# A change to a kernel

A Trainium2 kernel in raw Bass. Each change is traced through the code before it is run; then its result is given, and at the end why.

## The inputs

From the reference program:

~~~python
D_MODEL = 1024
BATCH = 1
SEQ = 256
DEPTH = 2
DEC_BATCH = 8
DEC_SEQ = 4
PAST_LEN = 256
PAGE_SIZE = 128
POOL_WIDTH = D_MODEL // 4
POOL_WINDOWS = (2, 4, 8, 16)
POOL_GROUPS = len(POOL_WINDOWS)
POOL_GROUP_WIDTH = POOL_WIDTH // POOL_GROUPS
POOL_BUF = max(POOL_WINDOWS) - 1
CONV_WIDTH = D_MODEL // 4
CONV_K = 31
CONV_BUF = CONV_K - 1
ATT_HEADS = 4
ATT_HEAD_DIM = D_MODEL // 8
ATT_WIDTH = ATT_HEADS * ATT_HEAD_DIM
ROT_DIM = ATT_HEAD_DIM // 4
ROPE_THETA = 500000.0
MOBA_BLOCK = 256
MOBA_TOPK = 3
MOBA_QUERY_ROWS = 128
MIX_WIDTH = POOL_WIDTH + CONV_WIDTH + ATT_WIDTH
IN_WIDTH = POOL_WIDTH + 2 * CONV_WIDTH + 3 * ATT_WIDTH
N_MEM = 256
MEM_HEADS = 4
MEM_HEAD_DIM = D_MODEL // MEM_HEADS
D_FF = ((8 * D_MODEL // 3 + 127) // 128) * 128
EPS = 1e-6
kernel_name = 'hybrid_pool_conv_moba_decoder_step'
~~~

The reference program's inputs, by name, type and shape:

~~~text
x_prompt: float32 [1, 256, 1024]
x_sample: float32 [8, 4, 1024]
cache_att_k: float32 [2, 20, 128, 4, 128]
cache_att_v: float32 [2, 20, 128, 4, 128]
cache_mem_k: float32 [2, 8, 256, 4, 256]
cache_mem_v: float32 [2, 8, 256, 4, 256]
state_pool: float32 [2, 8, 15, 256]
state_conv: float32 [2, 8, 30, 256]
page_table: int32 [8, 2]
mem_prompt: float32 [1, 256, 1024]
ln_ffn1: float32 [2, 1024]
w_ffn1_in: float32 [2, 1024, 5632]
w_ffn1_out: float32 [2, 2816, 1024]
ln_mix: float32 [2, 1024]
w_in: float32 [2, 1024, 2304]
pool_w: float32 [2, 4, 64, 64]
pool_scale: float32 [2, 256]
conv_dw_w: float32 [2, 31, 256]
conv_dw_b: float32 [2, 256]
conv_ln_g: float32 [2, 256]
conv_ln_b: float32 [2, 256]
conv_pw_w: float32 [2, 256, 256]
conv_pw_b: float32 [2, 256]
att_q_norm: float32 [2, 128]
att_k_norm: float32 [2, 128]
w_out: float32 [2, 1024, 1024]
ln_cross: float32 [2, 1024]
ln_mem: float32 [2, 1024]
w_cq: float32 [2, 1024, 1024]
w_ckv: float32 [2, 1024, 2048]
cq_norm: float32 [2, 256]
ck_norm: float32 [2, 256]
w_co: float32 [2, 1024, 1024]
ln_ffn2: float32 [2, 1024]
w_ffn2_in: float32 [2, 1024, 5632]
w_ffn2_out: float32 [2, 2816, 1024]
~~~

## The kernel

This version passes the check below. Parts that the changes do not touch are left out, as marked.

~~~python
from contextlib import ExitStack
import numpy as np
import concourse.bass as bass
from concourse import mybir
F32 = mybir.dt.float32
F32R = mybir.dt.float32r
I32 = mybir.dt.int32
ACT = mybir.ActivationFunctionType
ALU = mybir.AluOpType
AX = mybir.AxisListType
P = 128
D_MODEL, SEQ, DEPTH, SAMPLES, NEW, PAST, PAGE = 1024, 256, 2, 8, 4, 256, 128
TS = SAMPLES * NEW
T = SEQ + TS
KD = D_MODEL // P
D_FF = ((8 * D_MODEL // 3 + 127) // 128) * 128
KF = D_FF // P
POOL_W, CONV_W, HEADS, DH = 256, 256, 4, 128
ATT_W = HEADS * DH
WINDOWS = (2, 4, 8, 16)
PBUF, CONV_K = max(WINDOWS) - 1, 31
CBUF = CONV_K - 1
N_MEM, MDH = 256, 256
# ... lines 24 to 29 left out
ROWS = SAMPLES * HEADS * NEW
# ... lines 31 to 39 left out
                  ("conv_dw_b", 2), ("conv_ln_g", 2), ("conv_ln_b", 2), ("conv_pw_b", 2), ("att_q_norm", 1),
                  ("att_k_norm", 1), ("cq_norm", 2), ("conv_dw_w", 2 * CONV_K)):
    PROWS[_name] = (_at, _n)
    _at += _n
N_PROWS = _at
PARAMS_BY_POOL = ("conv_dw_w", "conv_dw_b", "conv_ln_g", "conv_ln_b", "conv_pw_b")
PARAMS_BY_ACT = tuple(_n for _n in PROWS if _n not in PARAMS_BY_POOL)
# ... lines 47 to 53 stand in the diff
WIN_COLUMNS = (1, 2, 3, 4, 5, 6, 0, 7, 8)
UNITS, TURNS = {}, {}
_u = _t = 0
for _name, _nu, _nt in (("f1in", KF, KF), ("f1out", 12, 4), ("win", 9, 0),
                        *((_n, 0, 1) for _n in MIX_ORDER), ("wout", 4, 4),
                        ("cq", 4, 4), ("ckv", 8, 0), *((_n, 0, 1) for _n in CX_ORDER), ("co", 4, 4), ("f2in", KF, KF),
                        ("f2out", 12, 4)):
    if _nu:
        UNITS[_name] = _u
# ... lines 63 to 70 left out
FIRST = 0
UNIT = 2048
OUT_PARTS = (8, 8, KF - 16)
def shape_constants():
# ... lines 75 to 79 left out
    rb, rt = np.arange(ROWS) // NEW % SAMPLES, np.arange(ROWS) % NEW
# ... lines 81 to 101 left out
def trunk_kernel(nc, a, o):
    with ExitStack() as ctx:
# ... lines 104 to 119 left out
        ck_gain = sb("ck_gain", [MDH])
# ... lines 121 to 136 left out
        new_probs_t = at("att_new_probs_t", [ROWS], F32, hl0 + 6144 + 4 * (PAST + TS))
# ... lines 138 to 140 left out
        cx_out_rows = at("cx_out_rows", [MDH], F32, hh0 + 4 * N_MEM)
# ... lines 142 to 195 left out
        mk = az("mk", [2, D_MODEL])
        mv = az("mv", [2, D_MODEL])
        mkt = az("mk_t", [KD, N_MEM])
# ... lines 199 to 201 left out
        G = ctx.enter_context(nc.psum_tensor("pairs", [P, 2, 2, 512], F32))
        M = ctx.enter_context(nc.psum_tensor("fixed", [P, 4, 512], F32))
        SCORES, STAT, OUTS, NEWS = 0, 1, 2, 3
        def sem(name):
            return ctx.enter_context(nc.semaphore(name))
        raw_landed = [sem(f"raw_landed{i}") for i in range(2)]
        hi_ready, lo_ready, unit_used = sem("hi_ready"), sem("lo_ready"), sem("unit_used")
        acc_ready, acc_free = sem("acc_ready"), sem("acc_free")
        ident_landed, const_landed, rows_landed, pages_landed = (sem(n) for n in ("ident_landed", "const_landed", "rows_landed", "pages_landed"))
        mem_turned, mem_taken = sem("mem_turned"), sem("mem_taken")
        act_rows_landed = sem("act_rows_landed")
        mem_landed, x_landed = sem("mem_landed"), sem("x_landed")
        fills_done, start_turned, start_taken = sem("fills_done"), sem("start_turned"), sem("start_taken")
        mem_sq, mem_norm = sem("mem_squared"), sem("mem_normed_s")
        sq_ready, stat_ready, root_ready, h_ready = (sem(n) for n in ("sq_ready", "stat_ready", "root_ready", "h_ready"))
        gate_scaled, silu_ready, g_ready = sem("gate_scaled"), sem("silu_ready"), sem("g_ready")
        x_rounded, m_rounded = sem("x_rounded"), sem("m_rounded")
        gate_ready, zsq_ready, rq_ready, z_normed, z_done = (
            sem(n) for n in ("gate_ready", "zsq_ready", "rq_ready", "z_normed", "z_done"))
        mixer_idle, mixer_params, states_in = sem("mixer_idle"), sem("mixer_params"), sem("states_in")
        tiles_free, out_landed, carry_landed = sem("tiles_free"), sem("out_landed"), sem("carry_landed")
        pooled, fresh_ready = sem("pooled"), sem("fresh_ready")
        kv_landed = [sem(f"kv_landed{i}") for i in range(4)]
        conv_new_done = sem("conv_new_done")
        act_landed = [sem(f"act_landed{i}") for i in range(2)]
        s_rows_out = sem("s_rows_out")
        kt_whole, act_passed, dve_passed = sem("kt_whole"), sem("act_passed"), sem("dve_passed")
        gate_in = sem("gate_in")
        r_ready, pool_in, y_rounded = sem("r_ready"), sem("pool_in"), sem("y_rounded")
        v_used, kt_half, score_done = sem("v_used"), sem("kt_half"), sem("score_done")
        q_diag_ready, news_done, s_bias, s_exp, s_probs, s_turned, s_probs_t = (
            sem(n) for n in ("q_diag_ready", "news_done", "s_bias", "s_exp", "s_probs", "s_turned", "s_probs_t"))
        p_bias, p_exp, p_probs = sem("p_bias"), sem("p_exp"), sem("p_probs")
        conv_done, ln_sum, ln_centred, ln_sq, ln_var, ln_root, ln_out, conv_silu = (
            sem(n) for n in ("conv_done", "ln_sum", "ln_centred", "ln_sq", "ln_var", "ln_root", "ln_out", "conv_silu"))
        y_ready, m_ready, mk_sq, mk_root, mk_ready = (
# ... lines 238 to 244 stand in the diff
        def cc(name, parts=P):
            return const[0:parts, COLS[name][0]:COLS[name][1]]
        ident = cc("ident")
        def par(L, name, k=0):
            r = PROWS[name][0] + k
            return prm_all[:, L, r:r + 1]
# ... lines 251 to 266 left out
        def spread_q(dve, att):
            for d in range(1 if att else 2):
                src = ap(z, (0 if att else d * T) + SEQ, [[NEW, SAMPLES], [T if att else 2 * T, HEADS], [1, NEW]])
                last = dve.tensor_copy(diagonal(d), src)
            last.then_inc(q_diag_ready, 1)
        def spread_p(dve):
            for c in range(2):
                ins = dve.tensor_copy(diagonal(c), M[:, SCORES, c * P:(c + 1) * P].rearrange("p (h b t) -> p b h t", h=HEADS, b=SAMPLES))
# ... lines 275 to 293 left out
        def passed(L, i, t):
            return turn_value(L, i, t) + 2
        def release(u):
            prev = u - 2
            if prev < 0:
                return "turn", -1
            for name in UNITS:
                nu = {"f1out": 12, "f2out": 12}.get(name)
                if nu and UNITS[name] <= prev < UNITS[name] + nu:
                    m, q = divmod(prev - UNITS[name], 3)
                    if q < 2:
                        return "unit", 2 * m + q + (8 if name == "f2out" else 0)
                    return "turn", TURNS[name][m]
            name = [n for n in UNITS if UNITS[n] <= prev and (n.startswith("f") or n in ("win", "wout", "cq", "ckv", "co"))][-1]
            return "turn", TURNS[name][prev - UNITS[name]]
# ... lines 309 to 395 left out
        def _(pool):
# ... lines 397 to 437 left out
            for L in range(DEPTH):
# ... lines 439 to 469 left out
                for b in (2, 3, 6, 7):
# ... lines 471 to 473 left out
                    else:
                        pool.wait_ge(v_used, L * (2 * SAMPLES) + b - 4 + 1)
                    pool.sem_inc(pool_passed, 1)
                    load_pages(pool, L, SAMPLES + b, numbers)
                pool.wait_ge(acc_free, passed(L, 0, TURNS["state_out"][0]))
# ... lines 479 to 488 left out
                for n in range(2 * SAMPLES):
                    b = n - SAMPLES
                    if n < 2:
                        pool.wait_ge(v_used, L * (2 * SAMPLES) + SAMPLES)
                    elif b < 2:
                        pool.wait_ge(acc_ready, passed(L, 0, TURNS["mem_k"][2 * (n - 2) + 1]))
                    elif b < 4:
                        pool.wait_ge(score_done, L * (2 * SAMPLES) + 2 * SAMPLES)
                    else:
                        pool.wait_ge(v_used, L * (2 * SAMPLES) + SAMPLES + b - 4 + 1)
# ... lines 499 to 503 left out
                pool.wait_ge(acc_free, passed(L, 0, TURNS["ckv"][7]))
                pool.dma_start(o["p_mem_k"][L, 0].rearrange("(c p) h d -> p c (h d)", p=P), mk[:, :, :]).then_inc(out_landed, 16)
# ... lines 506 to 510 left out
        def _(act):
            def copy(out, in_):
                return act.activation(out, in_, ACT.Copy)
            def split(L, i, u, base=0):
# ... lines 515 to 517 left out
                if kind == "turn":
                    act.wait_ge(acc_ready, passed(L, i, n_before))
                else:
                    act.wait_ge(unit_used, L * 16 + n_before + 1)
                for half in range(2):
                    s = slice(half * n, half * n + n)
                    copy(w_hi[:, u % 2, s], raw[:, u % 2, s]).then_inc(hi_ready, half_inc(u, half))
            NORMS = ("ln_ffn1", "ln_mix", "ln_cross", "ln_ffn2")
            def norm_in(L, n, m):
                if n == 0 and L == 0:
                    act.wait_ge(start_taken, 6)
                elif n == 0:
                    act.wait_ge(acc_free, passed(L - 1, 0, TURNS["f2out"][m]))
                else:
                    act.wait_ge(acc_free, passed(L, 0, TURNS[("", "f1out", "wout", "co")[n]][m]))
# ... lines 533 to 535 left out
            def norm_root(L, n):
                act.wait_ge(stat_ready, L * 4 + n + 1)
                act.activation(norm_r[:, :], M[:, STAT, 0:T], ACT.Sqrt, bias=eps, scale=1.0 / D_MODEL).then_inc(root_ready, 1)
# ... lines 539 to 572 left out
            for L in range(DEPTH):
# ... lines 574 to 578 left out
                def key_half(L, t, n, out):
                    act.wait_ge(acc_ready, passed(L, 0, t))
                    copy(out, G[:, t % 2, 0, :]).then_inc(kt_half, 1)
                def att_keys(b):
# ... lines 583 to 588 left out
                    act.wait_ge(acc_ready, passed(L, 0, t))
                    act.sem_inc(act_passed, 1)
                    copy(att_kt[:, b % 2, :, :].rearrange("p h c -> p (h c)"), G[:, t % 2, :, :].rearrange("p e c -> p (e c)")).then_inc(kt_whole, 1)
                    load_pages(act, L, b + 2, numbers)
                    act.drain()
                    act.wait_ge(acc_free, passed(L, 0, t - 1))
                    act.sem_inc(acc_free, 1)
# ... lines 596 to 600 left out
                for n in range(9):
# ... lines 602 to 607 left out
                    if 3 <= n <= 6:
                        act.wait_ge(acc_free, passed(L, 0, TURNS["win"][n - 1]))
                        act.activation(qk_squares[:, 2 * n - 6:2 * n - 4, :], z[:, 2 * n - 6:2 * n - 4, :], ACT.Square).then_inc(zsq_ready, 1)
                    if n == 6:
                        t = TURNS["qk_stat"][0]
                        act.wait_ge(acc_ready, passed(L, 0, t))
# ... lines 614 to 630 left out
                act.wait_ge(acc_ready, passed(L, 0, t))
# ... lines 632 to 634 left out
                act.activation(norm_r[:, :], M[:, STAT, 0:T], ACT.Sqrt, bias=eps, scale=1.0 / CONV_W).then_inc(ln_root, 1)
                for b in (4, 5):
                    numbers = page_numbers(act, b)
                    act.wait_ge(v_used, L * (2 * SAMPLES) + b - 4 + 1)
# ... lines 639 to 641 left out
                for c in range(2):
                    last = act.activation(conv_act[:, c, :], conv_acc[:, c, :], ACT.Silu, bias=par(L, "conv_ln_b", c))
                last.then_inc(conv_silu, 1)
                t = TURNS["pw"][0]
                act.wait_ge(acc_ready, passed(L, 0, t))
                for c in range(2):
                    act.activation(y_hi[:, 2 + c, :], G[:, t % 2, c, 0:T], ACT.Identity, bias=par(L, "conv_pw_b", c)).then_inc(y_rounded, 1)
                for n in range(4):
                    split(L, 0, UNITS["wout"] + n + 1)
# ... lines 651 to 657 left out
                    for k in (range(0, 2), range(2, 5), range(5, 8), ())[n]:
                        act.activation(y_hi[:, k, 0:N_MEM], mem_t[:, k, :], ACT.Copy, scale=par(L, "ln_mem", k)).then_inc(m_rounded, 1)
                act.wait_ge(acc_ready, passed(L, 0, TURNS["cq"][3]))
                for j in range(4):
                    act.wait_ge(acc_free, passed(L, 0, TURNS["cq"][j]))
                    act.activation(squares[:, 2 * j:2 * j + 2, :], z[:, 2 * j:2 * j + 2, :], ACT.Square).then_inc(zsq_ready, 1)
                for n in range(4):
# ... lines 665 to 671 stand in the diff
                        t = TURNS["cq_stat"][0]
                        act.wait_ge(acc_ready, passed(L, 0, t))
                        act.activation(cq_rms[0:KD, :], G[0:KD, t % 2, 0, 0:T], ACT.Sqrt, bias=small[0:KD, 0:1], scale=1.0 / MDH).then_inc(rq_ready, 1)
                    for b in (2 * n, 2 * n + 1):
                        for half in range(2):
                            if b >= 2 and half == 0:
# ... lines 678 to 680 left out
                act.activation(sm(40, 8), sm(32, 8), ACT.Sqrt, bias=eps, scale=1.0 / MDH).then_inc(mk_root, 1)
                split(L, 0, UNITS["ckv"] + 5)
                act.wait_ge(s_bias, L * 2 + 2)
                act.activation(cx_sprobs[:, :], M[:, SCORES, 0:N_MEM], ACT.Exp, bias=sm(5), scale=MDH ** -0.5, accum_out=sm(6)).then_inc(s_exp, 1)
                split(L, 0, UNITS["ckv"] + 6)
                split(L, 0, UNITS["ckv"] + 7)
                for j in range(2):
                    t = TURNS["cx_s"][j]
                    act.wait_ge(cx_bias, L * 2 + j + 1)
                    for e in range(2):
                        h = 2 * j + e
                        for c in range(2):
# ... lines 693 to 702 stand in the diff
                         G[:, t % 2, :, :].rearrange("p e (k t) -> p e k t", k=2)).then_inc(cx_hi, 1)
                for n in range(4):
                    split(L, 0, UNITS["co"] + n + 1)
                    if n > 0:
                        norm_in(L, 3, n - 1)
                norm_in(L, 3, 3)
                ffn(L, 1, "f2in", "f2out")
            for m in range(4):
                act.wait_ge(final_turned, m + 1)
                copy(y_rows[0:TS, 2, 2 * m * P:2 * (m + 1) * P], M[0:TS, 2 * (m % 2) + 1, 0:2 * P]).then_inc(sample_rows_ready, 1)
        @block.vector
        def _(dve):
            def tt(out, in0, in1, op):
                return dve.tensor_tensor(out, in0, in1, op)
            def stt(out, in0, scalar, in1, op0, op1):
                return dve.scalar_tensor_tensor(out, in0, scalar, in1, op0, op1)
            def split(L, i, u):
                n = chunks_of(u) * 128
                for half in range(2):
                    s = slice(half * n, half * n + n)
                    dve.wait_ge(hi_ready, half_value(L, i, u, half))
                    tt(w_lo[:, u % 2, s], raw[:, u % 2, s], w_hi[:, u % 2, s].bitcast(F32), ALU.subtract
                       ).then_inc(lo_ready, half_inc(u, half))
            def hi_lo(items, done, first_step=None):
                n = len(items)
                for k in range(n + 2):
                    if k < n and items[k][0] is not None:
                        items[k][0]()
                    if 1 <= k <= n:
                        _, src, hi, lo = items[k - 1]
                        dve.tensor_copy(hi, src)
                    if k >= 2:
                        _, src, hi, lo = items[k - 2]
                        done(tt(lo, src, hi.bitcast(F32), ALU.subtract), k - 2)
# ... lines 737 to 739 left out
            def norm_in(L, n, m):
                for k in (2 * m, 2 * m + 1):
                    dve.wait_ge(x_rounded, L * 32 + 8 * n + k + 1)
                    stt(h_lo[:, k, :], x[:, k, :], par(L, NORMS[n], k), h_hi[:, k, :].bitcast(F32), ALU.mult, ALU.subtract).then_inc(h_ready, 1)
                if m > 0:
                    dve.wait_ge(sq_ready, L * 16 + 4 * n + m + 1)
                    ins = tt(x_squares[:, 0:2, :], x_squares[:, 0:2, :], x_squares[:, 2 * m:2 * m + 2, :], ALU.add)
# ... lines 747 to 754 left out
            def scaled(out, in_):
                return tt(out, in_, ap(norm_r, 0, [[0, 2], [1, T]]), ALU.mult)
            def free(ins):
                return ins.then_inc(acc_free, 1)
            def acc(L, t, i=0):
                dve.wait_ge(acc_ready, passed(L, i, t))
                return G[:, t % 2, :, :]
            def residual(L, t, m, scale):
                pair = acc(L, t)
                free(stt(x[:, 2 * m:2 * m + 2, :], pair[:, :, 0:T], scale, x[:, 2 * m:2 * m + 2, :], ALU.mult, ALU.add))
            def ffn(L, which, fin, fout):
                u0, t0 = UNITS[fin], TURNS[fin][0]
                def pair_in(i):
                    for j in range(2):
# ... lines 769 to 774 left out
                        free(dve.drain())
                        dve.wait_ge(silu_ready, L * (2 * KF) + i * 2 + (which * KF + j + 1))
                        tt(gate_up[:, 1, :], gate_up[:, 0, :], gate_up[:, 1, :], ALU.mult)
                        dve.drain()
                        m = i * 2 + j
                        hi, lo = (g[:, m, :] if i is FIRST else g[:, bass.ds(m, 1), :].rearrange("p o t -> p (o t)") for g in (g_hi, g_lo))
                        dve.tensor_copy(hi, gate_up[:, 1, :])
                        dve.drain()
                        tt(lo, gate_up[:, 1, :], hi.bitcast(F32), ALU.subtract).then_inc(g_ready, 1)
# ... lines 784 to 813 left out
            def memory_taken():
                for n in range(4):
                    dve.wait_ge(mem_turned, n + 1)
                    dve.tensor_copy(mem_t[:, 2 * n:2 * n + 2, :], M[:, n, :].rearrange("p (k t) -> p k t", k=2)).then_inc(mem_taken, 1)
# ... lines 818 to 821 left out
            dve.sem_inc(acc_free, 2)
# ... lines 823 to 835 left out
            for L in range(DEPTH):
# ... lines 837 to 847 left out
                for c in range(2):
# ... lines 849 to 851 left out
                    last = dve.tensor_copy(pool_new(c)[:, :, 0:PBUF], pair[:, 1, 120 * c:120 * c + 120].rearrange("p (b r) -> p b r", b=SAMPLES))
# ... lines 853 to 863 left out
                def win(n, j0=0, j1=0):
# ... lines 865 to 869 left out
                    if n == 8:
                        dve.wait_ge(acc_free, passed(L, 0, TURNS["win"][n] - 1))
# ... lines 872 to 881 left out
                for c in range(2):
                    last = dve.tensor_copy(conv_new(c)[:, :, CBUF:], fresh[:, 2 + c, :].rearrange("p (b t) -> p b t", b=SAMPLES))
                last.then_inc(fresh_ready, 1)
# ... lines 885 to 890 left out
                free(dve.drain())
# ... lines 892 to 899 left out
                for j in range(4):
# ... lines 901 to 903 left out
                    free(dve.drain())
# ... lines 905 to 907 left out
                for place, j in enumerate(ROPE_ORDER):
                    if place == 2:
                        dve.wait_ge(acc_free, passed(L, 0, TURNS["att_k"][0]))
# ... lines 911 to 918 left out
                    tt(turned, turned, rope_tmp[0:ROPE_DIM, :, :], ALU.add).then_inc(z_done, 1)
                    dve.drain()
                spread_q(dve, att=True)
                for j in range(2):
                    if j == 1:
                        dve.wait_ge(acc_free, passed(L, 0, TURNS["att_k"][1]))
# ... lines 925 to 938 left out
                free(scaled(v_t[:, 2:4, :], win(8)[:, :, 0:T]))
                normalise_probs(dve, L, p_exp, L * 16 + 8, probs, (slice(0, P), slice(P, 384)), p_probs)
                dve.wait_ge(acc_free, passed(L, 0, TURNS["att_k"][5]))
                dve.sem_inc(dve_passed, 1)
                for j in range(2):
                    pair = acc(L, TURNS["att_pt"][j])
                    free(dve.tensor_copy(probs_t[:, 2 * j:2 * j + 2, :], pair[:, :, 0:384]))
# ... lines 946 to 949 left out
                dve.tensor_copy(sprobs[:, 0:PAST], M[:, SCORES, 0:PAST])
                tt(sprobs[:, PAST:], M[:, NEWS, 0:TS], cc("own"), ALU.add)
# ... lines 952 to 955 left out
                dve.wait_ge(acc_free, passed(L, 0, TURNS["att_k"][SAMPLES - 1]))
                dve.sem_inc(dve_passed, 1)
                for c in range(3):
# ... lines 959 to 961 left out
                    last = dve.tensor_copy(v_tok[0:n, c, :], pair[0:n, 1, :])
                    free(last)
# ... lines 964 to 969 left out
                for c in range(2):
                    last = stt(conv_acc[:, c, :], M[:, STAT, 0:T], -1.0 / CONV_W, conv_acc[:, c, :], ALU.mult, ALU.add)
                last.then_inc(ln_centred, 1)
                dve.wait_ge(s_turned, L * 2 + 1)
                spread_p(dve)
                dve.tensor_copy(new_probs_t[0:TS, :], M[0:TS, SCORES, PAST:PAST + ROWS]).then_inc(s_probs_t, 1)
                pair = acc(L, TURNS["pool"][0])
                dve.wait_ge(y_rounded, L * 4 + 2)
                for c in range(2):
                    last = stt(y_lo[:, c, :], pair[:, c, 0:T], par(L, "pool_scale", c), y_hi[:, c, :].bitcast(F32), ALU.mult, ALU.subtract
                               ).then_inc(y_ready, 1)
                free(dve.drain())
# ... lines 982 to 984 left out
                free(dve.tensor_copy(pstate[0:CBUF, 1, :], pair[0:CBUF, 1, 256:512]))
# ... lines 986 to 988 left out
                for c in range(2):
                    last = stt(conv_acc[:, c, :], conv_acc[:, c, :], par(L, "conv_ln_g", c), norm_r[:, :], ALU.mult, ALU.mult)
                last.then_inc(ln_out, 1)
                for j in range(2):
# ... lines 993 to 996 left out
                    free(tt(y_lo[:, s, 0:SEQ], pair[:, :, 0:SEQ], y_hi[:, s, 0:SEQ].bitcast(F32), ALU.subtract))
                pair = acc(L, TURNS["pw"][0])
                dve.wait_ge(y_rounded, L * 4 + 4)
                for c in range(2):
                    stt(y_lo[:, 2 + c, :], pair[:, c, 0:T], par(L, "conv_pw_b", c), y_hi[:, 2 + c, :].bitcast(F32), ALU.add, ALU.subtract
                        ).then_inc(y_ready, 1)
                free(dve.drain())
                dve.wait_ge(v_used, L * 16 + 8)
                dve.tensor_copy(att_out_rows[:, :], M[:, OUTS, 0:DH]).then_inc(s_rows_out, 1)
                new = acc(L, TURNS["att_so"][0])[:, 0, 0:ROWS].rearrange("p (h r) -> p h r", h=HEADS)
                hi, lo = y_hi[:, 4:8, SEQ:T], y_lo[:, 4:8, SEQ:T]
                dve.tensor_copy(hi, new)
                dve.drain()
                tt(lo, new, hi.bitcast(F32), ALU.subtract).then_inc(y_ready, 1)
                free(dve.drain())
                for n in range(4):
                    split(L, 0, UNITS["wout"] + n + 1)
                    if n > 0:
                        norm_in(L, 2, n - 1)
                    residual(L, TURNS["wout"][n], n, 1.0)
                norm_in(L, 2, 3)
                for n in range(4):
# ... lines 1019 to 1021 left out
                    for k in (range(0, 2), range(2, 5), range(5, 8), ())[n]:
                        dve.wait_ge(m_rounded, L * 8 + k + 1)
                        stt(y_lo[:, k, 0:N_MEM], mem_t[:, k, :], par(L, "ln_mem", k), y_hi[:, k, 0:N_MEM].bitcast(F32), ALU.mult, ALU.subtract
                            ).then_inc(m_ready, 1)
                    pair = acc(L, TURNS["cq"][n])
                    if n == 0:
                        dve.wait_ge(tiles_free, 2 * L + 1)
                    free(scaled(z[:, 2 * n:2 * n + 2, :], pair[:, :, 0:T]))
# ... lines 1030 to 1037 stand in the diff
                    split(L, 0, UNITS["ckv"] + n + 1)
                    ckv_out(n)
                    if n == 0:
                        dve.wait_ge(rq_ready, L * 2 + 2)
                        acc(L, TURNS["cq_stat"][0])
                        dve.reciprocal(cq_rms[0:KD, :], cq_rms[0:KD, :]).then_inc(r_ready, 1)
                        free(dve.drain())
                    for b in (2 * n, 2 * n + 1):
                        if b == 1:
                            for j in range(2):
                                pair = acc(L, TURNS["cq_root"][j])
                                for e in range(2):
                                    for d in range(2):
                                        k = 4 * j + 2 * e + d
                                        last = stt(z[:, k, :], z[:, k, :], par(L, "cq_norm", d), pair[:, e, 0:T], ALU.mult, ALU.mult)
                                free(last)
# ... lines 1054 to 1056 left out
                        for half in range(2):
# ... lines 1058 to 1061 left out
                            free(dve.tensor_copy(mem_kt[:, b % 2, 4 * half + 2:4 * half + 4, :].rearrange("p h c -> p (h c)"), pair[:, 1, :]))
                split(L, 0, UNITS["ckv"] + 5)
# ... lines 1064 to 1066 left out
                for c in range(2):
                    for h in range(HEADS):
                        s = slice(h * MDH, (h + 1) * MDH)
                        stt(mk[:, c, s], mk[:, c, s], sm(56 + 4 * c + h), ck_gain[:, :], ALU.mult, ALU.mult).then_inc(mk_ready, 1)
                ckv_out(4)
                dve.wait_ge(score_done, L * 16 + 2 * SAMPLES)
                dve.tensor_reduce(sm(64), M[:, SCORES, 0:N_MEM], AX.X, ALU.max, negate=True)
                dve.drain()
                dve.tensor_scalar(sm(5), sm(64), MDH ** -0.5, None, ALU.mult).then_inc(s_bias, 1)
# ... lines 1076 to 1079 left out
                split(L, 0, UNITS["ckv"] + 6)
                ckv_out(5)
                for j in range(2):
                    pair = acc(L, TURNS["mkt"][j])
                    free(dve.tensor_copy(mkt[:, 4 * j:4 * j + 4, :].rearrange("p (e k) t -> p e k t", e=2),
# ... lines 1085 to 1087 left out
                split(L, 0, UNITS["ckv"] + 7)
                ckv_out(6)
                for j in range(2):
                    pair = acc(L, TURNS["cx_s"][j])
# ... lines 1092 to 1094 left out
                    dve.tensor_scalar(sm(16 + 4 * j, 4), sm(72 + 4 * j, 4), MDH ** -0.5, None, ALU.mult).then_inc(cx_bias, 1)
                for j in range(2):
                    dve.wait_ge(p_exp, L * 16 + 8 + 4 * j + 4)
                    free(dve.reciprocal(sm(48 + 4 * j, 4), sm(24 + 4 * j, 4)))
                dve.drain()
                for h in range(HEADS):
                    for c in range(2):
                        s = slice(256 * c, 256 * c + 256)
                        dve.tensor_scalar(cx_probs[:, h, s], cx_probs[:, h, s], sm(48 + 2 * h + c), None, ALU.mult).then_inc(p_probs, 1)
                split(L, 0, UNITS["co"])
                ckv_out(7)
# ... lines 1106 to 1124 stand in the diff
                        norm_in(L, 3, n - 1)
                    residual(L, TURNS["co"][n], n, 1.0)
                norm_in(L, 3, 3)
                dve.sem_inc(mixer_idle, 1)
                dve.wait_ge(tiles_free, 2 * L + 2)
                ffn(L, 1, "f2in", "f2out")
        @block.tensor
        def _(pe):
            def mm(out, lhsT, rhs, start=True, stop=True, **kw):
                return pe.matmul(out, lhsT, rhs, start=start, stop=stop, **kw)
            def take(L, t, i=0):
                pe.wait_ge(acc_free, turn_value(L, i, t))
                return G[:, t % 2, :, :]
            def unit(L, i, u, pair, rhs, first=True, last=True, nk=8, k0=0, tokens=T, wait=None):
                for k in range(nk):
                    if k % (nk // 2) == 0:
                        pe.wait_ge(lo_ready, half_value(L, i, u, k // (nk // 2)) + 4)
                    if wait is not None:
                        wait(k0 + k)
                    r_hi, r_lo = rhs(k0 + k)
                    for m in range(2):
                        s = slice((2 * k + m) * P, (2 * k + m + 1) * P)
                        out = pair[:, m, 0:tokens]
                        mm(out, w_hi[:, u % 2, s], r_hi, first and k == 0, False)
                        mm(out, w_hi[:, u % 2, s], r_lo, False, False)
                        ins = mm(out, w_lo[:, u % 2, s], r_hi, False, last and k == nk - 1)
                return ins.then_inc(acc_ready if last else unit_used, 1)
            def norm(L, n):
                pe.wait_ge(sq_summed, L * 4 + n + 1)
                for k in range(2):
                    ins = mm(M[:, STAT, 0:T], ones[:, :], x_squares[:, k, :], k == 0, k == 1)
# ... lines 1156 to 1160 left out
            def ffn(L, which, n, fin, fout):
                def pair_in(i):
                    for j in range(2):
                        pair = take(L, TURNS[fin][j], i)
                        unit(L, i, UNITS[fin] + j, pair, h, wait=h_wait(L, n))
# ... lines 1166 to 1170 left out
                for m in range(4):
                    pair = take(L, TURNS[fout][m])
                    for q, nk in enumerate(OUT_PARTS):
                        unit(L, 0, UNITS[fout] + 3 * m + q, pair, lambda k: (g_hi[:, k, :], g_lo[:, k, :]),
                                   q == 0, q == 2, nk, 8 * q,
                                   wait=(lambda k: pe.wait_ge(g_ready, L * (2 * KF) + which * KF + k + 1)) if m == 0 else None)
# ... lines 1177 to 1182 left out
            def turn(out, in_, n=P):
                return pe.transpose(out, in_, ident[0:n, 0:n])
            def memory_turn():
                pe.wait_ge(mem_norm, 2)
                for n in range(4):
                    for e in range(2):
                        for c in range(2):
                            ins = turn(M[:, n, 256 * e + P * c:256 * e + P * c + P], rows_in[:, 1, c, (2 * n + e) * P:(2 * n + e + 1) * P])
                    ins.then_inc(mem_turned, 1)
            def final_turn(L, m):
                pe.wait_ge(acc_free, passed(L, 0, TURNS["f2out"][m]))
# ... lines 1194 to 1196 left out
                for c in range(3):
                    n = P if c < 2 else TS
                    for e in range(2):
                        at_e = (c % 2) * 2 * P + e * P
                        ins = turn(M[0:n, 2 * (m % 2) + c // 2, at_e:at_e + P], x[:, 2 * m + e, c * P:c * P + n])
                ins.then_inc(final_turned, 1)
            pe.sem_inc(acc_ready, 2)
            pe.wait_ge(ident_landed, 16)
            pe.wait_ge(x_landed, 32)
            for n in range(6):
                if n >= 4:
                    pe.wait_ge(start_taken, n - 3)
                if n == 4:
                    for k in range(KD):
                        ins = turn(M[:, n % 4, k * TS:(k + 1) * TS], x_sample_rows[:, k * P:(k + 1) * P], TS)
# ... lines 1212 to 1224 left out
            for L in range(DEPTH):
# ... lines 1226 to 1233 left out
                ins.then_inc(acc_ready, 1)
                def win(n):
                    pair = take(L, TURNS["win"][n])
                    unit(L, 0, UNITS["win"] + n, pair, h, wait=h_wait(L, 1))
# ... lines 1238 to 1245 left out
                def att_turned(b):
# ... lines 1247 to 1252 left out
                    ins.then_inc(acc_ready, 1)
# ... lines 1254 to 1263 left out
                ins.then_inc(acc_ready, 1)
                win(6)
                pe.wait_ge(r_ready, L * 2 + 1)
                for j in range(4):
# ... lines 1268 to 1270 left out
                    ins.then_inc(acc_ready, 1)
                win(7)
                for place, j in enumerate(ROPE_ORDER):
# ... lines 1274 to 1277 left out
                    ins.then_inc(acc_ready, 1)
                    if place == 1:
                        att_turned(0)
                for j in range(2):
# ... lines 1282 to 1289 left out
                    ins.then_inc(acc_ready, 1)
# ... lines 1291 to 1296 left out
                for j in range(2):
                    pair = take(L, TURNS["att_pt"][j])
                    pe.wait_ge(p_probs, L * 16 + 4 * j + 4)
                    for e in range(2):
                        hd = 2 * j + e
                        turn(pair[:, e, 0:P], probs[:, hd, 0:P])
                        turn(pair[:, e, P:2 * P], probs[:, hd, P:2 * P])
                        ins = turn(pair[:, e, 2 * P:3 * P], probs[:, hd, 2 * P:3 * P])
                    ins.then_inc(acc_ready, 1)
                att_keys(4)
                att_keys(5)
                for hd in range(HEADS):
                    ins = mm(M[head_rows(hd), NEWS, 0:TS], z[:, hd, SEQ:T], z[:, HEADS + hd, SEQ:T])
# ... lines 1310 to 1313 left out
                for c in range(3):
                    pair = take(L, TURNS["tok"][c])
                    n = P if c < 2 else TS
                    for hd in range(HEADS):
                        turn(pair[0:n, 0, hd * P:(hd + 1) * P], z[:, HEADS + hd, c * P:c * P + n])
                        ins = turn(pair[0:n, 1, hd * P:(hd + 1) * P], v_t[:, hd, c * P:c * P + n])
                    ins.then_inc(acc_ready, 1)
                pe.wait_ge(conv_done, L + 1)
                pe.wait_ge(conv_new_done, L + 1)
                for c in range(2):
                    ins = mm(M[:, STAT, 0:T], ones[:, :], conv_acc[:, c, :], c == 0, c == 1)
                ins.then_inc(ln_sum, 1)
                pe.wait_ge(s_probs, L * 2 + 1)
                for c in range(2):
                    turn(M[:, SCORES, c * P:(c + 1) * P], sprobs[:, c * P:(c + 1) * P])
                turn(M[0:TS, SCORES, 2 * P:3 * P], sprobs[:, 2 * P:]).then_inc(s_turned, 1)
                pair = take(L, TURNS["pool"][0])
                pe.wait_ge(pooled, L + 1)
                pe.wait_ge(mixer_params, L * 96 + 96)
                for c in range(2):
                    d = pool_diff(c)
                    mm(pair[:, c, 0:SEQ], pool_w[:, c, :], d[:, PBUF:PBUF + SEQ])
                    new = d[:, PBUF + SEQ:].rearrange("p (b r) -> p b r", b=SAMPLES)[:, :, PBUF:]
                    ins = mm(pair[:, c, SEQ:T].rearrange("p (b t) -> p b t", b=SAMPLES), pool_w[:, c, :], new)
                ins.then_inc(acc_ready, 1)
                pair = take(L, TURNS["state_out"][0])
                pe.wait_ge(fresh_ready, L + 1)
                for k in range(4):
                    turn(pair[0:TS, 0, k * P:(k + 1) * P], fresh[:, k, :])
                for c in range(2):
                    turn(pair[0:PBUF, 1, c * P:(c + 1) * P], pxt[:, c, SEQ:SEQ + PBUF])
                    ins = turn(pair[0:CBUF, 1, 256 + c * P:256 + (c + 1) * P], cxt[:, c, SEQ:SEQ + CBUF])
                ins.then_inc(acc_ready, 1)
                pe.wait_ge(ln_sq, L + 1)
                for c in range(2):
                    ins = mm(M[:, STAT, 0:T], ones[:, :], conv_sq[:, c, :], c == 0, c == 1)
# ... lines 1350 to 1352 left out
                for hd in range(HEADS):
                    mm(M[head_rows(hd), OUTS, 0:DH], new_probs_t[0:TS, head_rows(hd)], v_tok[0:TS, 2, hd * DH:(hd + 1) * DH], True, False,
                       skip_group_check=True)
                def att_values(b):
# ... lines 1357 to 1359 left out
                    for c in range(PAGES):
                        for hd in range(HEADS):
                            ins = mm(M[head_rows(hd), OUTS, 0:DH], diag[:, c, b * HEADS + hd, :], tile[:, b % 2, c, hd * DH:(hd + 1) * DH],
                                     False, b == SAMPLES - 1 and c == PAGES - 1, skip_group_check=True)
                    ins.then_inc(v_used, 1)
                for b in range(4):
                    att_values(b)
                for j in range(2):
                    pair = take(L, TURNS["att_o"][j])
                    pe.wait_ge(acc_free, passed(L, 0, TURNS["att_pt"][j]))
# ... lines 1370 to 1375 left out
                    ins.then_inc(acc_ready, 1)
                pair = take(L, TURNS["pw"][0])
                pe.wait_ge(conv_silu, L + 1)
                for m in range(2):
                    for k in range(2):
                        ins = mm(pair[:, m, 0:T], pw_w[:, k, m * P:(m + 1) * P], conv_act[:, k, :], k == 0, k == 1)
                ins.then_inc(acc_ready, 1)
                for b in range(4, SAMPLES):
                    att_values(b)
                pair = take(L, TURNS["att_so"][0])
                pe.wait_ge(s_rows_out, L + 1)
# ... lines 1387 to 1396 stand in the diff
                    if n == 0:
                        norm(L, 2)
                def ckv(n):
                    u = UNITS["ckv"] + n
                    pair = take(L, TURNS["ckv"][n])
                    for k in range(KD):
                        if k % 4 == 0:
# ... lines 1404 to 1411 left out
                    ins.then_inc(acc_ready, 1)
                def mem_keys(b):
                    pe.wait_ge(kv_sem(True, b), kv_value(L, True, b))
                    for half in range(2):
                        pair = take(L, TURNS["mem_k"][2 * b + half])
                        for q in range(4):
                            for c in range(2):
                                hd = 4 * half + q
                                col = 256 * (q % 2) + P * c
                                ins = turn(pair[:, q // 2, col:col + P], mem_kv[:, b % 2, c, hd * P:(hd + 1) * P])
                        ins.then_inc(acc_ready, 1)
                def mem_scores(b):
                    pe.wait_ge(acc_free, passed(L, 0, TURNS["mem_k"][2 * b + 1]))
                    for d in range(2):
                        for hd in range(HEADS):
                            ins = mm(M[head_rows(hd), SCORES, 0:N_MEM], diag[:, d, b * HEADS + hd, :], mem_kt[:, b % 2, 2 * hd + d, :],
                                     b == 0 and d == 0, b == SAMPLES - 1 and d == 1, skip_group_check=True)
                    ins.then_inc(score_done, 1)
                def mem_values(b):
                    n = SAMPLES + b
                    tile = mem_v2 if b % 4 >= 2 else mem_kv
                    pe.wait_ge(kv_sem(True, n), kv_value(L, True, n))
                    for c in range(2):
                        for hd in range(HEADS):
                            ins = mm(M[head_rows(hd), OUTS, 0:MDH], diag[:, c, b * HEADS + hd, :], tile[:, b % 2, c, hd * MDH:(hd + 1) * MDH],
                                     b == 0 and c == 0, b == SAMPLES - 1 and c == 1, skip_group_check=True)
                    ins.then_inc(v_used, 1)
                pe.wait_ge(m_ready, L * 8 + 8)
                for n in range(4):
                    ckv(n)
                    if n == 0:
                        pair = take(L, TURNS["cq_stat"][0])
# ... lines 1444 to 1447 left out
                        ins.then_inc(acc_ready, 1)
                    for b in (2 * n, 2 * n + 1):
                        if b == 1:
                            pe.wait_ge(r_ready, L * 2 + 2)
                            for j in range(2):
                                pair = take(L, TURNS["cq_root"][j])
                                for e in range(2):
                                    ins = mm(pair[:, e, 0:T], from_row(2 * j + e), cq_rms[0:KD, :])
                                ins.then_inc(acc_ready, 1)
# ... lines 1457 to 1462 left out
                ckv(4)
                ckv(5)
                pe.wait_ge(mk_ready, L * 8 + 8)
                for j in range(2):
                    pair = take(L, TURNS["mkt"][j])
                    for q in range(4):
                        for c in range(2):
                            hd = 4 * j + q
                            col = 256 * (q % 2) + P * c
                            ins = turn(pair[:, q // 2, col:col + P], mk[:, c, hd * P:(hd + 1) * P])
                    ins.then_inc(acc_ready, 1)
                pe.wait_ge(s_probs, L * 2 + 2)
                for c in range(2):
                    ins = turn(M[:, SCORES, c * P:(c + 1) * P], cx_sprobs[:, c * P:(c + 1) * P])
                ins.then_inc(s_turned, 1)
                ckv(6)
                pe.wait_ge(z_done, L * 5 + 5)
                pe.wait_ge(acc_free, passed(L, 0, TURNS["mkt"][1]))
                for j in range(2):
                    pair = take(L, TURNS["cx_s"][j])
                    for e in range(2):
                        for c in range(2):
                            for d in range(2):
                                hd = 2 * (2 * j + e) + d
                                ins = mm(pair[:, e, 256 * c:256 * c + 256], z[:, hd, c * P:(c + 1) * P], mkt[:, hd, :], d == 0, d == 1)
                    ins.then_inc(acc_ready, 1)
                pe.wait_ge(s_probs_t, L * 2 + 2)
                for b in range(0, 3):
                    mem_values(b)
                ckv(7)
                for b in range(3, 5):
                    mem_values(b)
                for j in range(2):
                    pair = take(L, TURNS["cx_pt"][j])
                    pe.wait_ge(p_probs, L * 16 + 8 + 4 * j + 4)
                    for e in range(2):
                        for c in range(2):
                            for m in range(2):
# ... lines 1501 to 1510 stand in the diff
                        hh = 2 * j + e
                        for d in range(2):
                            s = slice((2 * hh + d) * P, (2 * hh + d + 1) * P)
# ... lines 1514 to 1529 stand in the diff
    "p_att_k": (DEPTH, 1, SEQ, HEADS, DH), "p_att_v": (DEPTH, 1, SEQ, HEADS, DH),
    "p_mem_k": (DEPTH, 1, N_MEM, HEADS, MDH), "p_mem_v": (DEPTH, 1, N_MEM, HEADS, MDH),
    "p_pool": (DEPTH, 1, PBUF, POOL_W), "p_conv": (DEPTH, 1, CBUF, CONV_W),
    "s_att_k": (DEPTH, SAMPLES, NEW, HEADS, DH), "s_att_v": (DEPTH, SAMPLES, NEW, HEADS, DH),
    "s_pool": (DEPTH, SAMPLES, PBUF, POOL_W), "s_conv": (DEPTH, SAMPLES, CBUF, CONV_W),
}
# ... lines 1536 to 1543 left out
    ins = {key[3:]: nc.dram_tensor(key, a.shape, _mybir.dt.from_np(a.dtype), kind="ExternalInput").ap() for key, a in arrays.items()}
# ... lines 1545 to 1548 left out
~~~

## The check

Each version is built for the chip and then run in the instruction-level simulator with its race detector on. The run must end, and the outputs must be finite and agree with the reference within bounds. A version can fail by a data race, a semaphore race, a deadlock, NaN or inf, wrong values, a read of memory that it has not written, or a refusal by the build. The simulator fills memory that was never written with NaN and refuses most reads of bytes that still belong to an earlier tile. The race detector takes semaphore waits and drains, with what follows from them, as order. Queue order serves between TensorE's matmuls and transposes, except in the row-tile case below; on another engine it does not order a compute instruction's write after an earlier compute instruction's read, whatever the distance. It also counts as data races, when nothing orders them, two engines on one PSUM bank and 32-partition quadrant, reads included; two matmuls from different row tiles of one tiling mode into one bank and quadrant; and two Pool instructions in which different Q7 cores both read or both write the same 16 partitions, the cores being counted from each operand's start partition. A wait on an engine's compute instruction covers its earlier compute instructions. Most reads of SBUF or PSUM bytes last written under another tensor's name are refused, padding included.

## Change 1, to the kernel above

~~~diff
--- before.py
+++ after.py
@@ -47,7 +47,7 @@
 CX_ORDER = []
 for _n in range(4):
     CX_ORDER += ["ckv"] + (["cq_stat"] + ["mem_k"] * 2 + ["cq_root"] * 2 + ["mem_k"] * 2 if _n == 0 else ["mem_k"] * 4)
-CX_ORDER += ["ckv", "ckv", "mkt", "mkt", "ckv", "cx_s", "cx_s", "ckv", "cx_pt", "cx_pt", "cx_o", "cx_o", "cx_so"]
+CX_ORDER += ["ckv", "ckv", "mkt", "mkt", "ckv", "cx_s", "cx_s", "ckv", "cx_pt", "cx_pt", "cx_o", "cx_so", "cx_o"]
 MIX_ORDER = (["state_in"] + ["win"] * 6 + ["qk_stat", "win"] + ["qk_root"] * 4 + ["win"] + ["rope"] * 2 + ["att_k"] + ["rope"] * 2 + ["att_s", "att_k", "att_s"]
              + ["att_k"] * 2 + ["win"] + ["att_k"] * 2 + ["att_pt"] * 2 + ["att_k"] * 2 + ["tok"] * 3 + ["pool", "state_out"]
              + ["att_o"] * 2 + ["pw", "att_so"])
@@ -238,7 +238,7 @@
             sem(n) for n in ("y_ready", "m_ready", "mk_sq", "mk_root", "mk_ready"))
         rows_ready, sample_rows_ready, final_landed = sem("rows_ready"), sem("sample_rows_ready"), sem("final_landed")
         final_turned = sem("final_turned")
-        cx_hi, cx_rows_out = sem("cx_hi"), sem("cx_rows_out")
+        cx_hi, cx_rows_out, mk_copied = sem("cx_hi"), sem("cx_rows_out"), sem("mk_copied")
         cx_bias, sq_summed = sem("cx_bias"), sem("sq_summed")
         sp_passed, pool_passed, pe_passed = sem("sp_passed"), sem("pool_passed"), sem("pe_passed")
         x_sample_rows = mem_kt[0:TS, 1, 0:4, :].rearrange("p k c -> p (k c)")
@@ -665,7 +665,10 @@
                     t = TURNS["ckv"][n]
                     split(L, 0, UNITS["ckv"] + n + 1)
                     for c in range(2):
-                        act.wait_ge(acc_ready, passed(L, 0, t))
+                        if c == 0:
+                            act.wait_ge(acc_ready, passed(L, 0, t))
+                        else:
+                            act.wait_ge(mk_copied, L * 4 + n + 1)
                         act.activation(G[:, t % 2, c, 256:512], G[:, t % 2, c, 0:MDH], ACT.Square,
                                        accum_out=sm(32 + 4 * c + n)).then_inc(mk_sq, 1)
                     if n == 0:
@@ -693,10 +696,9 @@
                             act.activation(cx_probs[:, h, 256 * c:256 * c + 256], G[:, t % 2, e, 256 * c:256 * c + 256], ACT.Exp,
                                            bias=sm(16 + 2 * h + c), scale=MDH ** -0.5, accum_out=sm(24 + 2 * h + c)).then_inc(p_exp, 1)
                 split(L, 0, UNITS["co"])
-                for j in range(2):
-                    if j == 1:
-                        act.wait_ge(v_used, L * 16 + 16)
-                        copy(cx_out_rows[:, :], M[:, OUTS, 0:MDH]).then_inc(cx_rows_out, 1)
+                act.wait_ge(v_used, L * 16 + 16)
+                copy(cx_out_rows[:, :], M[:, OUTS, 0:MDH]).then_inc(cx_rows_out, 1)
+                for j in range(2):
                     t = TURNS["cx_o"][j]
                     act.wait_ge(acc_ready, passed(L, 0, t))
                     copy(y_hi[:, 4 * j:4 * j + 4, 0:SEQ].rearrange("p (e k) t -> p e k t", e=2),
@@ -1030,8 +1032,11 @@
                 def ckv_out(n):
                     pair = acc(L, TURNS["ckv"][n])
                     if n < HEADS:
+                        dve.tensor_copy(mk[:, 1, n * MDH:(n + 1) * MDH], pair[:, 1, 0:MDH]).then_inc(mk_copied, 1)
+                        dve.wait_ge(mk_sq, L * 8 + 2 * n + 1)
+                        dve.tensor_copy(mk[:, 0, n * MDH:(n + 1) * MDH], pair[:, 0, 0:MDH])
                         dve.wait_ge(mk_sq, L * 8 + 2 * n + 2)
-                        free(dve.tensor_copy(mk[:, :, n * MDH:(n + 1) * MDH], pair[:, :, 0:MDH]))
+                        free(dve.drain())
                     else:
                         free(dve.tensor_copy(mv[:, :, (n - HEADS) * MDH:(n - HEADS + 1) * MDH], pair[:, :, 0:MDH]))
                 for n in range(4):
@@ -1106,19 +1111,21 @@
                 for j in range(2):
                     pair = acc(L, TURNS["cx_pt"][j])
                     free(dve.tensor_copy(cx_probs_t[:, 2 * j:2 * j + 2, :], pair))
-                for j in range(2):
+                def prompt_out(j):
                     pair = acc(L, TURNS["cx_o"][j]).rearrange("p e (k t) -> p e k t", k=2)
                     hi = y_hi[:, 4 * j:4 * j + 4, 0:SEQ].rearrange("p (e k) t -> p e k t", e=2)
                     lo = y_lo[:, 4 * j:4 * j + 4, 0:SEQ].rearrange("p (e k) t -> p e k t", e=2)
                     dve.wait_ge(cx_hi, L * 2 + j + 1)
-                    free(tt(lo, pair, hi.bitcast(F32), ALU.subtract))
+                    tt(lo, pair, hi.bitcast(F32), ALU.subtract).then_inc(y_ready, 1)
+                    free(dve.drain())
+                prompt_out(0)
                 new = acc(L, TURNS["cx_so"][0])[:, 0, 0:2 * ROWS].rearrange("p (d h r) -> p h d r", d=2, h=HEADS)
                 hi, lo = (y[:, :, SEQ:T].rearrange("p (h d) r -> p h d r", d=2) for y in (y_hi, y_lo))
                 dve.tensor_copy(hi, new)
                 dve.drain()
-                last = tt(lo, new, hi.bitcast(F32), ALU.subtract)
-                last.then_inc(y_ready, 1)
+                tt(lo, new, hi.bitcast(F32), ALU.subtract).then_inc(y_ready, 1)
                 free(dve.drain())
+                prompt_out(1)
                 for n in range(4):
                     split(L, 0, UNITS["co"] + n + 1)
                     if n > 0:
@@ -1387,10 +1394,12 @@
                 turn(pair[:, 0, 0:ROWS], att_out_rows[:, :]).then_inc(acc_ready, 1)
                 def y(k):
                     return y_hi[:, k, :], y_lo[:, k, :]
-                pe.wait_ge(y_ready, L * 6 + 5)
+                def mixed(k):
+                    if k % 2 == 0:
+                        pe.wait_ge(y_ready, L * 8 + (2, 4, 5, 5)[k // 2])
                 for n in range(4):
                     pair = take(L, TURNS["wout"][n])
-                    unit(L, 0, UNITS["wout"] + n, pair, y)
+                    unit(L, 0, UNITS["wout"] + n, pair, y, wait=mixed if n == 0 else None)
                 for n in range(4):
                     pair = take(L, TURNS["cq"][n])
                     unit(L, 0, UNITS["cq"] + n, pair, h, wait=h_wait(L, 2))
@@ -1501,10 +1510,9 @@
                                 ins = turn(pair[:, e, 256 * m + P * c:256 * m + P * c + P],
                                            cx_probs[:, 2 * j + e, 256 * c + P * m:256 * c + P * m + P])
                     ins.then_inc(acc_ready, 1)
-                for j in range(2):
-                    if j == 1:
-                        for b in range(5, SAMPLES):
-                            mem_values(b)
+                for b in range(5, SAMPLES):
+                    mem_values(b)
+                for j in range(2):
                     pair = take(L, TURNS["cx_o"][j])
                     pe.wait_ge(acc_free, passed(L, 0, TURNS["cx_pt"][j]))
                     for e in range(2):
@@ -1514,16 +1522,18 @@
                             for m in range(2):
                                 ins = mm(pair[:, e, 256 * d:256 * d + 256], mv[:, m, s], cx_probs_t[:, hh, 256 * m:256 * m + 256], m == 0, m == 1)
                     ins.then_inc(acc_ready, 1)
-                pair = take(L, TURNS["cx_so"][0])
-                pe.wait_ge(cx_rows_out, L + 1)
-                for d in range(2):
-                    ins = turn(pair[:, 0, d * ROWS:(d + 1) * ROWS], cx_out_rows[:, d * P:(d + 1) * P])
-                ins.then_inc(acc_ready, 1)
-                pe.wait_ge(y_ready, L * 6 + 6)
-                pe.wait_ge(acc_free, passed(L, 0, TURNS["cx_o"][1]))
+                    if j == 0:
+                        pair = take(L, TURNS["cx_so"][0])
+                        pe.wait_ge(cx_rows_out, L + 1)
+                        for d in range(2):
+                            ins = turn(pair[:, 0, d * ROWS:(d + 1) * ROWS], cx_out_rows[:, d * P:(d + 1) * P])
+                        ins.then_inc(acc_ready, 1)
+                def crossed(k):
+                    if k % 4 == 0:
+                        pe.wait_ge(y_ready, L * 8 + 7 + k // 4)
                 for n in range(4):
                     pair = take(L, TURNS["co"][n])
-                    unit(L, 0, UNITS["co"] + n, pair, y)
+                    unit(L, 0, UNITS["co"] + n, pair, y, wait=crossed if n == 0 else None)
                 ffn(L, 1, 3, "f2in", "f2out")
 _OUTS = {
     "y_prompt": (1, SEQ, D_MODEL), "y_sample": (SAMPLES, NEW, D_MODEL),
~~~

### Trace

1. Hunks in order.
 (a) `CX_ORDER` ends `cx_o, cx_so, cx_o` instead of `cx_o, cx_o, cx_so`. This changes turn numbers and the G slots (`t % 2`).
 (b) A new semaphore, `mk_copied`.
 (c) ACT, in the ckv loop: the c=1 square waits on `mk_copied` instead of `acc_ready`.
 (d) ACT: the wait on `v_used` and the copy into `cx_out_rows` move ahead of both `cx_o` copies.
 (e) DVE `ckv_out`: one copy becomes two half copies, with waits on `mk_sq`, and the free moves to a drain.
 (f) DVE: `prompt_out(0)`, then cx_so, then `prompt_out(1)`. `y_ready` rises three times here instead of once.
 (g) PE wout: the single wait on `y_ready` becomes `mixed`.
 (h) PE: `mem_values` 5 to 7 move before `cx_o[0]`.
 (i) PE: the cx_so turn goes between the two cx_o turns, the final two waits go, and `crossed` comes in.

2. Turn bookkeeping (a). Call the turn of `cx_pt[0]` a. Then `cx_pt[1]`=a+1, `cx_o[0]`=a+2, `cx_so`=a+3, `cx_o[1]`=a+4, `co[0]`=a+5. With both counters opened at 2 and `passed = turn_value + 2`, `take(t)` asks that turn t-2 has been freed. PE raises `acc_ready` in the order cx_pt, cx_pt, cx_o0, cx_so, cx_o1, co. DVE frees in the order cx_pt, cx_pt, `prompt_out(0)`, cx_so, `prompt_out(1)`, residual. Both match the list. Its length is unchanged, so later turns keep their number and slot. The counts agree.

3. G slots for those turns. cx_o0 uses the slot of cx_pt0, cx_so that of cx_pt1, cx_o1 that of cx_o0, co0 that of cx_so, co1 that of cx_o1. Can PE overwrite cx_o0 while ACT still reads it? `take(cx_o[1])` needs the free of a+2. That is `free(dve.drain())` after a `tt`, itself after `dve.wait_ge(cx_hi, L * 2 + j + 1)`, which ACT raises on its copy. Both readers are covered. co0 overwrites cx_so, whose only reader is DVE, drained before its free. co1's take needs cx_o1 freed. So the removed `acc_free, passed(cx_o[1])` wait leaves no slot open.

4. Bank sharing inside `ckv_out` (e) with (c), n=0, L=0. Once `acc_ready` passes, DVE copies `pair[:, 1, 0:MDH]` while ACT squares `G[:, t % 2, 0, ...]`, reading and writing columns of that same bank 0. G is `[P, 2, 2, 512]` F32, so each last row is 2048 bytes, one bank. The Trainium skill's PSUM page makes two engines collide on one bank and quadrant, reads included; here they sit on banks 1 and 0. ACT's c=1 square waits `mk_copied >= 1`, set when the bank 1 copy completes. DVE's bank 0 copy waits `mk_sq >= 1`, set by the c=0 square. They swap banks, each after the other has left. Then `mk_sq >= 2` precedes the drain that frees.

5. Counts for that: `mk_sq` rises twice per n, c=0 first, 8 per layer; the waits are L*8+2n+1 and L*8+2n+2. For n=3, L=1 they are 15 and 16, matching the total of 16. `mk_copied` rises once per n, 4 per layer; the last wait is 1*4+3+1=8, the total. ACT's c=1 square has lost its own `acc_ready` wait: is PE's write still before it? `mk_copied` comes from a copy after `pair = acc(...)`, which waits on that value. It follows.

6. Could the mutual waits lock? ACT issues `split(ckv+n+1)`, then the c=0 square, then waits on DVE. DVE does `split(ckv+n+1)`, needing only ACT's earlier `hi_ready`, then the bank 1 copy, which needs only PE. DVE then waits for the c=0 square, which ACT has already issued unconditionally on DVE's copy. At n=0 DVE reaches `ckv_out(0)` before its wait on `rq_ready`; ACT gives `rq_ready` after its squares. For n=1 to 3 both engines come from the same mem_k work of n-1. No cycle.

7. Bytes of mk. The bank 1 half is written before the first square completes now. Does some ACT access to older bytes there lose its order? DVE's split has waited on `hi_ready`, posted by ACT just before the squares, so only the c=0 square is newly concurrent, and it touches G and `sm(32 + n)`. Earlier layer users are held by `tiles_free, 2 * L + 1`, still ahead. Later readers wait on the free or follow it: the drain covers both copies, and pool's DMA waits `acc_free` for ckv 7. Operands are fp32 PSUM to SBUF copies, legal on VectorE.

8. Moved ACT copy (d). It reads `M[:, OUTS]` after `v_used, L * 16 + 16`: 8 attention and 8 memory values per layer, so all matmuls into OUTS are in. `cx_out_rows` lies at `hh0 + 4 * N_MEM`; what else lies in that region is partly in left-out lines. What order did the move remove? Earlier the wait for `cx_o[0]` also stood ahead. Now `v_used` 16 comes from PE after the cx_pt turns, which waited `p_probs` L*16+16, which followed ACT's last `p_exp`. So PE's reads, DVE's normalising and ACT's own exponentials are all before. Only the cx_pt evacuations by DVE into `cx_probs_t` lose that order; those bytes are read later by PE, and the copy preceded cx_o1's reads before too, so no shared bytes are indicated.

9. Deadlock in the cross tail (h), (i). `mem_values` 5 to 7 wait on their loads; pool issues those for b >= 4 after `v_used` L*16+8+b-3, at most the value of `mem_values(3)`, already past. PE then does cx_o0, which needs `cx_pt[0]` freed, with no later ACT step involved. cx_so needs `cx_rows_out`, which ACT posts before touching cx_o0. cx_o1 needs cx_o0 freed, hence ACT's first cx_hi copy, which needs only cx_o0. DVE waits for cx_so between the two, which PE issues before cx_o1. `cx_pt[1]` freed is still awaited at j=1, protecting `cx_probs_t` heads 2 and 3. The chain runs forward.

10. `y_ready` totals. Printed increments per layer: pool 2, pw 2, att_so 1, then cx_o0, cx_so, cx_o1: 8. For L=0, `mixed` waits 2 at k=0, 4 at k=2, 5 at k=4 and 6. Chunks 0,1 are pool, 2,3 conv, 4 to 7 attention. The att_o lows carry no increment, but they are earlier on DVE than the att_so one, and a wait covers earlier instructions; their y_hi came from DVE too, before it subtracted. L=1 waits 10, 12, 13; after L=0 the count is 8. All increments are DVE's, in order, so no two can meet one wait in different ways.

11. `crossed`: k=0 waits L*8+7, k=4 L*8+8. At 7, cx_o0 (chunks 0 to 3, columns 0:256) and cx_so (all chunks, columns 256:288) are both in; at 8 chunks 4 to 7 are complete. Had the threshold been 6, the sample columns would be missing; it is 7. `unit` calls `wait(k0 + k)` with k0=0, every k, so both fire. n=1 to 3 follow on the PE queue.

12. wout starting early (g): `wout[0]` takes the slot of pw, freed after DVE's drain; att_so, being read by DVE, is in the other slot. ACT's and DVE's remaining y writes touch chunks not yet read. Later rewriting of y_hi by ACT for memory is gated in lines 651 to 657, left out, and was not changed.

13. y buffers in the tail: ACT writes chunks 4:8, columns 0:256 while PE may only read chunks 0:4 after 7. DVE's sample write goes to columns 256:288, disjoint from ACT's. Memory contents there were last read by ckv(7), before cx_o. The removed name `last` is not used later in the printed lines.

14. Weighing. No fault was found. The riskiest access is ACT's c=1 square beside DVE's half copies on one G pair, closed by `act.wait_ge(mk_copied, L * 4 + n + 1)` and `dve.wait_ge(mk_sq, L * 8 + 2 * n + 1)`. What remains is any left-out user of `y_ready` or of the old turn order. The forecast is that this version passes.

Verdict before the run: it passes the check (chance of passing: 88 in 100).

### Result

The version passed the check. It also gave the right result on a Trainium2 chip.

## Why change 1 passed

A near version failed with a data race:

~~~text
PsumBankConflict: PSUM bank conflict (core 0): Activation READ(pairs) and the earlier DVE READ(pairs) both use PSUM bank 0, partitions 0-31, and nothing orders them: the earlier instruction is DVE instruction #420 and engine Activation is only synchronized with DVE instructions through #417.
Prior Instruction I-3782 : DVE TensorCopy wait:S[acc_ready]>=77 out=[dt.float32@mk_116_set:[[2048, 128], [1024, 2], [1, 256]]] in=[dt.float32@pairs_set:[[2048, 128], [512, 2], [1, 256]]] 
[cut]
~~~

From that version to this one:

~~~diff
--- before.py
+++ after.py
@@ -239,5 +239,5 @@
         rows_ready, sample_rows_ready, final_landed = sem("rows_ready"), sem("sample_rows_ready"), sem("final_landed")
         final_turned = sem("final_turned")
-        cx_hi, cx_rows_out = sem("cx_hi"), sem("cx_rows_out")
+        cx_hi, cx_rows_out, mk_copied = sem("cx_hi"), sem("cx_rows_out"), sem("mk_copied")
         cx_bias, sq_summed = sem("cx_bias"), sem("sq_summed")
         sp_passed, pool_passed, pe_passed = sem("sp_passed"), sem("pool_passed"), sem("pe_passed")
@@ -666,5 +666,8 @@
                     split(L, 0, UNITS["ckv"] + n + 1)
                     for c in range(2):
-                        act.wait_ge(acc_ready, passed(L, 0, t))
+                        if c == 0:
+                            act.wait_ge(acc_ready, passed(L, 0, t))
+                        else:
+                            act.wait_ge(mk_copied, L * 4 + n + 1)
                         act.activation(G[:, t % 2, c, 256:512], G[:, t % 2, c, 0:MDH], ACT.Square,
                                        accum_out=sm(32 + 4 * c + n)).then_inc(mk_sq, 1)
@@ -1030,5 +1033,7 @@
                     pair = acc(L, TURNS["ckv"][n])
                     if n < HEADS:
-                        dve.tensor_copy(mk[:, :, n * MDH:(n + 1) * MDH], pair[:, :, 0:MDH])
+                        dve.tensor_copy(mk[:, 1, n * MDH:(n + 1) * MDH], pair[:, 1, 0:MDH]).then_inc(mk_copied, 1)
+                        dve.wait_ge(mk_sq, L * 8 + 2 * n + 1)
+                        dve.tensor_copy(mk[:, 0, n * MDH:(n + 1) * MDH], pair[:, 0, 0:MDH])
                         dve.wait_ge(mk_sq, L * 8 + 2 * n + 2)
                         free(dve.drain())
~~~

The riskiest place is one `ckv` pair, where DVE now copies key rows out while ACT squares the same pair. The rule is in the check and in the Trainium skill's PSUM page: two engines on one bank and 32-partition quadrant conflict, reads included, and the page gives it as a hardware error.

The near version copied both banks with a single `dve.tensor_copy(mk[:, :, ...], pair[:, :, 0:MDH])` gated only by `acc_ready`, and ACT squared on the same wait. Its message names that copy: I-3782, `wait:S[acc_ready]>=77`, `[512, 2]` over `pairs`, against an ACT read of bank 0. The message prints no ACT instruction; it is likely the `c == 0` square.

The passing version staggers the two. DVE copies half 1 while ACT squares half 0. ACT enters half 1 only after `act.wait_ge(mk_copied, L * 4 + n + 1)`, and DVE enters half 0 only after `dve.wait_ge(mk_sq, L * 8 + 2 * n + 1)`. Each raise precedes the wait that needs it, so there is no cycle. The kernel before the change was protected by waiting for both squares, `L * 8 + 2 * n + 2`, before its copy.

In the tail, three `y_ready` raises meet thresholds 7 and 8, and eight per layer match `L * 8`.

The trace in hindsight. Step 4 decided it: the bank swap and its two waits are exactly what the near version lacked. Steps 5 and 6 hold on recount (15 and 16 of 16 for `mk_sq`, 8 of 8 for `mk_copied`).

Step 8 is false where it says "Only the cx_pt evacuations by DVE into cx_probs_t lose that order". The old ACT copy also followed PE's `cx_o[0]` matmuls, which read `mv` and `cx_probs_t`; and of the evacuations only `cx_pt[0]` was ordered that way, since PE waited for `cx_pt[1]` after `mem_values`. The printed lines do not show what shares `cx_out_rows`' bytes; the pass settles that doubt for the simulator, and the chip gave the right result.

Steps 7, 8, 12 and 13 rested partly on left-out lines.

To carry over. When two engines are let onto one PSUM pair together, check that each bank has a wait handing it from one engine to the other, even where both only read it. When turns are reordered, recount the semaphore thresholds of their consumers per layer.
